# A change to a kernel

A Trainium2 kernel in raw Bass. Each change is traced through the code before it is run; then its result is given, and at the end why.

## The inputs

From the reference program:

~~~python
D_MODEL = 1024
BATCH = 1
SEQ = 2048
DEPTH = 1
DEC_BATCH = 8
DEC_SEQ = 4
PAST_LEN = 2048
PAGE_SIZE = 128
W_GROUP = D_MODEL // 4
D_MIX = 4 * W_GROUP
N_HEADS = 4
HEAD_DIM = W_GROUP // N_HEADS
N_IN_COLS = 9 * W_GROUP
CONV_A = 4
CONV_B = 3
RGLRU_C = 8.0
POOL_WINDOWS = (2, 4, 8, 16)
POOL_BUF = max(POOL_WINDOWS) - 1
POOL_GROUP = W_GROUP // len(POOL_WINDOWS)
D_FF = 4 * D_MODEL
Q_BLOCK = 128
SB_BIAS_INIT = -7.0
ALPHA = (2.0 * DEPTH) ** 0.25
BETA = (8.0 * DEPTH) ** -0.25
LN_EPS = 1e-5
kernel_name = "hybrid_parallel_heads_decode_step"
~~~

The reference program's inputs, by name, type and shape:

~~~text
x_prompt: float32 [1, 2048, 1024]
x_sample: float32 [8, 4, 1024]
cache_k: float32 [1, 160, 128, 4, 64]
cache_v: float32 [1, 160, 128, 4, 64]
state_rglru_h: float32 [1, 8, 256]
state_conv_a: float32 [1, 8, 3, 256]
state_conv_b: float32 [1, 8, 2, 256]
state_pool: float32 [1, 8, 15, 256]
page_table: int32 [8, 16]
ln_in_g: float32 [1024]
ln_in_b: float32 [1024]
w_in: float32 [1, 1024, 2304]
conv_a_w: float32 [1, 4, 256]
conv_a_b: float32 [1, 256]
lru_wa: float32 [1, 4, 64, 64]
lru_ba: float32 [1, 256]
lru_wx: float32 [1, 4, 64, 64]
lru_bx: float32 [1, 256]
lru_lambda: float32 [1, 256]
conv_b_w: float32 [1, 3, 256]
sb_bias: float32 [1, 4]
pool_w: float32 [1, 4, 64, 64]
pool_scale: float32 [1, 256]
w_out: float32 [1, 1024, 1024]
ln1_g: float32 [1, 1024]
ln1_b: float32 [1, 1024]
w_ff1: float32 [1, 1024, 4096]
w_ff2: float32 [1, 4096, 1024]
ln2_g: float32 [1, 1024]
ln2_b: float32 [1, 1024]
~~~

## The kernel

This version passes the check below. Parts that the changes do not touch are left out, as marked.

~~~python
from contextlib import ExitStack, contextmanager
import numpy as np
import concourse.bass as bass
from concourse import mybir
F32 = mybir.dt.float32
F32R = mybir.dt.float32r
I32 = mybir.dt.int32
ACT = mybir.ActivationFunctionType
ALU = mybir.AluOpType
P = 128
D = 1024
KT = D // P
# ... lines 13 to 112 left out
SLOT_AT = {}
for _b, _n in enumerate(SHARE):
    for _j in range(_n):
        SLOT_AT[base_of(_b) + 8 + _j] = ALONE + sum(SHARE[:_b]) + _j
ROWS2 = (1, 2, 4, 6)
KORD = (0, 1, 2, 3, 6, 7, 4, 5)
NEED = (4, 8, 12, 16, 16)
GRP = 4
FIN = NC_IN - GRP
P_STEPS = [(p, b) for b in range(NB) for p in range(GRP)]
P_STEPS += [(p, b) for p in range(GRP, FIN) for b in range(NB)]
P_STEPS += [(p, b) for b in range(NB) for p in range(FIN, NC_IN) if b < NB - 1 or p < NC_IN - 2]
N_P = len(P_STEPS)
P_AT = {pb: j for j, pb in enumerate(P_STEPS)}
FIN_AT = P_AT[FIN, 0]
STG = 4
STORES = [16 * len(range(u, N_P, STG)) for u in range(STG)]
PORD = [(XA, 0), (GA, 0), (XA, 1), (GA, 1), (XB, 0), (GC, 0), (GB, 0), (XP, 0), (XB, 1), (GC, 1), (GB, 1), (XP, 1)] + [
    (g, c) for g in (K, Q, V) for c in (0, 1)]
P_OF = {gc: p for p, gc in enumerate(PORD)}
A_AT = {21 + 3 * n: n for n in range(2 * NB)}
B_AT = {j: n for n, j in enumerate((37, 40, 43, 46, 49, 55, 57, 59, 61, 63))}
D_AT = {j: n for n, j in enumerate((50, 52, 54, 56, 58, 60, 62, 64, 66, 68))}
SPLIT = {16: 4, 17: 5, 24: 6, 29: 7, 34: 8, 39: 9, 44: 10, 49: 11, 54: 12, 59: 13, 64: 14, 66: 15, 67: 16, 69: 17, 84: 18, 86: 19}
SLOT_OF = {14: 0, 15: 3, 16: 2, 17: 1, 18: 2, 19: 0}
FREED = {4: 0, 5: 1, 14: 12, 15: 3, 16: 2, 17: 13, 18: 16, 19: 14}
A_IN = [16 * (2 * (n // 2 + 1) + 2 * len([m for m in range(n % 2, n + 1, 2) if m % NB == NB - 1])) for n in range(2 * NB)]
B_IN = [16 * (3 * (n + 1) + (n + 1) // NB) for n in range(2 * NB)]
D_IN = [16 * (n // 2 + 1 + 2 * len([m for m in range(n % 2, n + 1, 2) if m % NB == NB - 1])) for n in range(2 * NB)]
LASTW = SEQ - (NB - 1) * BLK
SUNITS = 2 * 4 * DECB
K_AT, V_AT = 10, 33
def p_slot(p):
    return p if p < GRP else SLOT_OF.get(p, p % 2)
def last_p_step(p):
    return P_AT[p, NB - 1] if (p, NB - 1) in P_AT else P_AT[p, NB - 2]
def freed_by(p):
    return FREED.get(p, p - 2)
def p_taus(j, half):
    tau = 2 * (j - 78) + 1 + half
    return [tau] if 0 <= tau < ALONE else []
V_AT_STEP = {78: 0, 81: 1, 83: 2}
V_AT_SLOT = {24: 3, 40: 4, 60: 5, 80: 6, 110: 7}
def v_made(h, a):
    return 2 * a + h // 2
def v_tiles_done(tau):
    return len(V_AT_STEP) + len([t for t in V_AT_SLOT if t < tau])
TOPS = [t for t in range(N_UNITS) if SETS[t // 4][0] == SETS[t // 4][2]]
def last_bank(half, m):
    if half == 0:
        return (N_P + N_STEPS - 3 + m) % 3
    return last_bank(0, m - 1) if m else 3
def unit(t):
    v, i = divmod(t, 4)
    c, h, a = SETS[v]
    return v, i, CHW if a < c else (i + 1) * P, a == c
def build(nc, x_all, w_all, pvec, lnp, rows2, gates_a, gates_x, poolw, sbh, sbr, masks, ident_d, ck, cv, ptab,
          st_h, st_a, st_b, st_p, y_out, kv_out, so_out):
    ctx = ExitStack()
    with ctx:
        def sb(name, shape, dt=F32, stack=ctx):
            return stack.enter_context(nc.sbuf_tensor(name, shape, dt))
        def sem(name):
            return ctx.enter_context(nc.semaphore(name))
        proj_d = nc.dram_tensor("proj_scratch", (NC_IN, P, TOK), F32, kind="Internal").ap()
        x1_d = nc.dram_tensor("x1_scratch", (KT, P, TOK), F32, kind="Internal").ap()
        vt_d = nc.dram_tensor("v_scratch", (CH, 2, P, 2, 4 * P), F32, kind="Internal").ap()
        y_d = nc.dram_tensor("mixed_scratch", (KT, P, TOK), F32, kind="Internal").ap()
        PS = ctx.enter_context(nc.psum_tensor("PS", [P, 8, 512], F32))
        ident = sb("ident", [P, P])
        raw = sb("w_raw", [P, 2, KT * P])
        wh = sb("w_hi", [P, 2, KT * P], F32R)
        wl = sb("w_lo", [P, 2, KT * P], F32R)
        pv = sb("pv", [P, 2, NPV])
        ln_gb = sb("ln_gb", [P, 4, KT])
        mask = sb("mask", [P, DECT + 32])
        hs = sb("hs", [P, 2, DECB])
        bias_h = sb("bias_h", [P, NH + 1])
        nbias_h = sb("nbias_h", [P, NH + 1])
        bn = sb("bn", [P, 4, 2, 6])
# ... lines 193 to 198 stand in the diff
        lam = sb("lam", [P, 2, 8])
        so = sb("so", [P, 2, SO_N])
        bmask = sb("bmask", [P, DECB, DECT])
        with ExitStack() as e1:
            xlate = sb("x_late", [P, NB - 2, 2, KT, BLK], F32R, e1)
            stage = sb("stage", [P, STG, BLK], F32, e1)
            xearly = sb("x_early", [P, 2, 2, KT, BLK], F32R, e1)
            with ExitStack() as f:
                whp = [sb("w_hi_2", [P, KT * P], F32R, f)]
                wlp = [sb("w_lo_2", [P, KT * P], F32R, f)]
                whp.append(sb("w_hi_3", [P, KT * P], F32R, f))
                wlp.append(sb("w_lo_3", [P, KT * P], F32R, f))
                rows_a = sb("rows_a", [P, NR, D], F32, f)
                xf = sb("x_full", [P, 4, BLK], F32, f)
            with ExitStack() as f:
                ax = sb("a_x", [P, 2, LASTW + BUFA + DECB * (BUFA + DECT)], F32, f)
                ag = sb("a_gate", [P, 2, BLK], F32, f)
                axc = sb("a_conv", [P, 2, BLK], F32, f)
                ar = sb("a_r", [P, BLK], F32, f)
                ai = sb("a_i", [P, BLK], F32, f)
                aq = sb("a_root", [P, BLK], F32, f)
                at = sb("a_t", [P, BLK], F32, f)
                ah_ = sb("a_state", [P, 2, BLK], F32, f)
                bx = sb("b_x", [P, BUFB + BLK], F32, f)
                bc = sb("b_c", [P, BUFB + BLK], F32, f)
                bg = sb("b_gate", [P, BLK], F32, f)
                bu = sb("b_u", [P, LASTW + BUFB + DECB * (BUFB + DECT)], F32, f)
                bo = sb("b_out", [P, BLK], F32, f)
                dx = sb("d_x", [P, 2, LASTW + BUFP + DECB * (BUFP + DECT)], F32, f)
                d1 = sb("d_sum_a", [P, LASTW + BUFP + DECB * (BUFP + DECT)], F32, f)
                d2 = sb("d_sum_b", [P, LASTW + BUFP + DECB * (BUFP + DECT)], F32, f)
                d5 = sb("d_mean", [P, BLK], F32, f)
                d6 = sb("d_out", [P, BLK], F32, f)
        with ExitStack() as e1:
            sb("x2_and_x3", [P, 2, 2, KT, BLK], F32, e1)
            rows_b = sb("rows_b", [P, NR, D], F32, e1)
            sb("behind_rows_b", [P, P], F32, e1)
            xf2 = sb("x_full_2", [P, 4, BLK], F32, e1)
        def x_hi(b):
            return xearly[:, b, 0, :, :] if b < 2 else xlate[:, b - 2, 0, :, :]
        def x_lo(b):
            return xearly[:, b, 1, :, :] if b < 2 else xlate[:, b - 2, 1, :, :]
        def x_full(b, k, n=1):
            t = xf2 if b < NB - 1 and k >= 4 else xf
            return t[:, k % 4:k % 4 + n, :] if n > 1 else t[:, k % 4, :]
        def x_rows(b):
            return rows_b if b % 2 else rows_a
        def wp_hi(p):
            if p >= NC_IN:
                return w_hi(p - NC_IN)
            return wh[:, p_slot(p), :] if p_slot(p) < 2 else whp[p_slot(p) - 2][:, :]
        def wp_lo(p):
            if p >= NC_IN:
                return w_lo(p - NC_IN)
            return wl[:, p_slot(p), :] if p_slot(p) < 2 else wlp[p_slot(p) - 2][:, :]
        with ExitStack() as e:
            ah = sb("a_hi", [P, KT, BLK], F32R, e)
            al = sb("a_lo", [P, KT, BLK], F32R, e)
            xr = sb("x_residual", [P, KT, BLK], F32, e)
            acc = sb("mlp_sum", [P, KT, BLK], F32, e)
            hh = sb("h_hi", [P, KT, BLK], F32R, e)
            hl = sb("h_lo", [P, KT, BLK], F32R, e)
            hf = sb("h_full", [P, 2, BLK], F32, e)
            ptb = sb("ptb", [1, DECB * NPG], I32, e)
            sb("behind_ptb", [P, 2 * BLK - P], F32, e)
            with ExitStack() as e4:
                khl = sb("k_hi_lo", [P, 2, 2, CHW], F32R, e4)
                vmk = sb("v_made", [P, 2, 4, P], F32R, e4)
                vhl = sb("v_hi_lo", [P, 4, P], F32R, e4)
                qs = sb("q_hi_lo", [P, 2, CHW], F32R, e4)
                nP = sb("n_prompt", [P, 5, CHW + 1], F32, e4)
                sP = sb("s_prompt", [P, 3, CHW], F32, e4)
                wth = sb("wT_hi", [P, 4, CHW], F32R, e4)
                wtl = sb("wT_lo", [P, 4, CHW], F32R, e4)
            with ExitStack() as e4:
                ghl = sb("pages_hi_lo", [P, 2, 2, 4 * 2 * P], F32R, e4)
                sS = sb("s_sample", [P, PAST + SMP], F32, e4)
                kqs = sb("qkv_sample", [P, 6, SMP], F32, e4)
                knw = sb("k_new_hi_lo", [P, 2, 2, SMP], F32R, e4)
                vnw = sb("v_new_hi_lo", [SMP, 2, 2 * P], F32R, e4)
                wnw = sb("w_new_hi_lo", [SMP, DECB, 32], F32R, e4)
                sel = sb("row_pairs", [P, 2, 4, 8], F32, e4)
                ycs = sb("ycs", [P, 2, SMP], F32, e4)
                with ExitStack() as e5:
                    nS = sb("n_sample", [P, PAST + SMP + 1], F32, e5)
                    qw = sb("q_windows", [P, 2368], F32R, e5)
                    zS = sb("z_sample", [P, CHW], F32, e5)
                    with ExitStack() as e6:
                        zlow = sb("z_low_part", [P, CHW], F32, e6)
                    with ExitStack() as e6:
                        qn = sb("q_new_hi_lo", [P, 2, 2, P], F32R, e6)
                with ExitStack() as e5:
                    wsp = sb("wT_sample", [P, NPG, DECB, 32], F32R, e5)
                    yrow = sb("y_rows", [P, 2, 2 * P], F32, e5)
            sb("x0_and_x1", [P, 2, 2, KT, BLK], F32, e)
            whc = sb("w_hi_c", [P, KT * P], F32R, e)
            wlc = sb("w_lo_c", [P, KT * P], F32R, e)
            gb2 = sb("gb2", [P, 2, D], F32, e)
            kst = sb("k_rows", [P, CHW], F32, e)
            qst = sb("q_rows", [P, CHW], F32, e)
            ytm = sb("y_low_part", [HD, CHW], F32, e)
            ych = sb("y_head", [HD, CHW], F32, e)
            with ExitStack() as e3:
                nat3 = sb("nat3", [P, NR, D], F32, e3)
            with ExitStack() as e3:
                pg = sb("pages", [P, RING, 4 * 2 * P], F32, e3)
            with ExitStack() as e3:
                yin = sb("y_block", [P, KT, BLK], F32, e3)
        def w_hi(n):
            return wh[:, n % 3 - 1, :] if n % 3 else whc[:, :]
        def w_lo(n):
            return wl[:, n % 3 - 1, :] if n % 3 else wlc[:, :]
        s_const = sem("const_in")
        s_raw = [sem("raw_in0"), sem("raw_in1")]
        s_wh, s_wl = sem("w_hi_made"), sem("w_lo_made")
        s_xin, s_t1st = [sem("xin_in_a"), sem("xin_in_b")], [sem(f"x1_stored{n}") for n in range(4)]
        s_ve, s_std, s_nmr = sem("var_made"), sem("std_made"), sem("nmr_made")
        s_nat, s_natv = sem("tile_normalised"), sem("tile_normalised_by_vector")
        s_root = sem("root_tried")
        s_xr0 = [sem(f"first_rows_in{n}") for n in range(NR)]
        s_bt = sem("back_transposed")
        s_xh, s_xl = sem("x_hi_made"), sem("x_lo_made")
        s_pst, s_ev1 = sem("proj_step_done"), sem("proj_evacuated")
        s_stg = [sem(f"stage_stored{n}") for n in range(STG)]
        s_act, s_dve = sem("act_own"), sem("dve_own")
        s_ain = [sem("a_inputs_in0"), sem("a_inputs_in1")]
        s_bin = sem("b_inputs_in")
        s_din = [sem("d_inputs_in0"), sem("d_inputs_in1")]
        s_hin = sem("lru_states_in")
        s_mzero = sem("gate_weights_zeroed")
        s_axc, s_agp, s_agev, s_aact, s_amade = sem("a_conv_made"), sem("a_gates_done"), sem("a_gates_evacuated"), sem("a_act_done"), sem("ya_made")
        s_bmade = sem("yb_made")
        s_dmean, s_dgp, s_dev = sem("d_mean_made"), sem("d_product_done"), sem("yd_made")
        s_mst = [sem("ya_stored"), sem("yb_stored"), sem("yd_stored")]
        s_lam = sem("lambda_step")
        s_sodone = sem("states_collected")
        s_bm = sem("bmask_made")
        s_pt = sem("page_table_in")
        s_kqs = sem("sample_qkv_in")
        s_qn = sem("q_new_split")
        s_qw, s_kn, s_nm = sem("q_windows_made"), sem("k_new_split"), sem("new_masked")
        s_vnt, s_vnh, s_vnl = sem("v_new_transposed"), sem("v_new_hi_made"), sem("v_new_lo_made")
        s_pg = [sem(f"pages_in{n}") for n in range(RING)]
# ... lines 342 to 414 left out
        def _(sp):
# ... lines 416 to 440 left out
            const(ident[:, :], ident_d)
# ... lines 442 to 604 left out
            for n in range(N_STEPS):
# ... lines 606 to 623 left out
                if b >= 1 and r - 1 in ROWS2:
                    store_row(b - 1, ROWS2.index(r - 1))
# ... lines 626 to 646 left out
        def _(pe):
            def turn_back(b, k):
# ... lines 649 to 653 left out
                for j in range(NR):
                    ins = pe.transpose(PS[:, 4 + k % 4, j * ROW:(j + 1) * ROW], x_rows(b)[0:ROW, j, k * P:(k + 1) * P],
                                       ident[0:ROW, 0:ROW])
# ... lines 657 to 713 left out
            def turn(t):
# ... lines 715 to 718 left out
                for j in range(w // P):
                    ins = pe.transpose(PS[:, 5 + 2 * (t % 2), j * P:(j + 1) * P], sP[:, t % 3, j * P:(j + 1) * P], ident[:, :])
                ins.then_inc(s_tr, 1)
            def turn_v(m):
# ... lines 723 to 725 left out
                for j in range(4):
                    ins = pe.transpose(PS[:, 4, j * P:(j + 1) * P], vmk[:, 0, j, :].bitcast(F32), ident[:, :])
# ... lines 728 to 754 left out
            def sample_new():
                pe.wait_ge(s_kqs, 96)
                for hp in range(2):
                    ins = pe.transpose(PS[0:SMP, 4, hp * P:(hp + 1) * P], kqs[:, 4 + hp, :], ident[:, :])
# ... lines 759 to 768 left out
            def sample_turn(u):
# ... lines 770 to 774 left out
                for hp in range(2):
                    for g in range(4):
                        ins = pe.transpose(PS[:, 4 + 2 * (u % 2) + hp, g * P:(g + 1) * P],
                                           pg[:, u % RING, g * 2 * P + hp * P:g * 2 * P + (hp + 1) * P], ident[:, :])
# ... lines 779 to 791 left out
            def sample_w_turn(k):
# ... lines 793 to 797 left out
                if k == 0:
                    pe.transpose(PS[0:SMP, 5, 0:P], sS[:, PAST:PAST + SMP], ident[:, :])
                for j in range(4):
                    t = 4 * (3 - k) + j
                    ins = pe.transpose(PS[:, 4 + 2 * (k % 2), j * P:(j + 1) * P], sS[:, t * P:(t + 1) * P], ident[:, :])
# ... lines 803 to 912 left out
            def forward(src, e, j, lnb):
                for k in range(KT):
                    bank = 4 + 2 * (j % 2) + k // 4
                    ins = pe.transpose(PS[0:ROW, bank, (k % 4) * P:(k % 4 + 1) * P], src[:, k, j * ROW:(j + 1) * ROW], ident[:, :])
                ins.then_inc(s_ft, 1)
            def first_half(src):
                for j in range(NR):
                    for k in range(4):
                        ins = pe.transpose(PS[0:ROW, 4 + j, k * P:(k + 1) * P], src[:, k, j * ROW:(j + 1) * ROW], ident[:, :])
                    ins.then_inc(s_fh, 1)
            def second_half(src, done, js=range(NR)):
                for j in js:
                    pe.wait_ge(s_fc, done + j + 1)
                    for k in range(4):
                        ins = pe.transpose(PS[0:ROW, 4 + j, k * P:(k + 1) * P], src[:, 4 + k, j * ROW:(j + 1) * ROW], ident[:, :])
# ... lines 928 to 936 left out
            def norm1_back(b, ks):
                for k in ks:
# ... lines 939 to 945 left out
                    for j in range(NR):
                        ins = pe.transpose(PS[:, 4 + k % 4, j * ROW:(j + 1) * ROW], nat3[0:ROW, j, k * P:(k + 1) * P],
                                           ident[0:ROW, 0:ROW])
# ... lines 949 to 967 left out
            for n in range(N_STEPS):
# ... lines 969 to 978 left out
                if b >= 0:
# ... lines 980 to 988 left out
                    if b >= 1 and r in ROWS2:
                        norm2_row(b - 1, ROWS2.index(r))
# ... lines 991 to 1007 left out
        def _(act):
# ... lines 1009 to 1019 left out
                act.wait_ge(s_ve, b + 1)
                act.activation(std[0:ROW, :], var[0:ROW, :], ACT.Sqrt).then_inc(s_std, 1)
            def block_norm(b):
                act.wait_ge(s_nmr, b + 1)
                for j in (0, 2):
                    row = x_rows(b)[0:ROW, j, :]
                    act.activation(row, row, ACT.Identity, bias=nmr[0:ROW, j:j + 1], scale=rstd[0:ROW, j:j + 1]).then_inc(s_nat, 2)
            def block_back(b, ks):
                for k in ks:
                    if k % 2 == 0:
                        act.wait_ge(s_bt, b * KT + k + 1)
                        place_free(act, s_xl, b, k)
                        act.activation(x_full(b, k), PS[:, 4 + k % 4, 0:BLK], ACT.Identity, bias=ln_gb[:, 1, k:k + 1],
                                       scale=ln_gb[:, 0, k:k + 1]).then_inc(s_xfa, 1)
                        wait_apart(act, s_xfa, b * 4 + k // 2 + 1)
                    else:
                        act.wait_ge(s_xfd, b * 4 + k // 2 + 1)
                    act.activation(x_hi(b)[:, k, :], x_full(b, k), ACT.Copy).then_inc(s_xh, 1)
            def put_out(j):
                act.wait_ge(s_pst, j + 1)
                if j >= STG:
                    act.wait_ge(s_stg[j % STG], 16 * (j // STG))
                act.activation(stage[:, j % STG, :], PS[:, j % 3, 0:BLK], ACT.Copy).then_inc(s_ev1, 1)
            act.wait_ge(s_mzero, 1)
            act.activation(std[0:ROW, :], gsel[0:ROW, 0, 0, 0:NR], ACT.Sqrt).then_inc(s_root, 1)
            wait_apart(act, s_root, 1)
            block_std(0)
            block_norm(0)
            split_hi(0)
            act.wait_ge(s_const, 32)
            block_back(0, range(KT))
            split_hi(1)
            put_out(0)
            split_hi(2)
            put_out(1)
            split_hi(3)
            block_std(1)
            block_norm(1)
            put_out(2)
            block_back(1, range(KT))
            for b in range(1, NB - 1):
                j = b * GRP
                put_out(j - 1)
                put_out(j)
                block_std(b + 1)
                block_norm(b + 1)
                put_out(j + 1)
                block_back(b + 1, range(4))
                put_out(j + 2)
                block_back(b + 1, range(4, KT))
            put_out((NB - 1) * GRP - 1)
            def a_act(n):
                c, b = divmod(n, NB)
                if n:
                    act.wait_ge(s_amade, n)
                act.wait_ge(s_agp, 2 * n + 1)
                act.activation(ar[:, :], PS[:, 6, 0:BLK], ACT.Sigmoid, bias=pv[:, c, PBA:PBA + 1]).then_inc(s_agev, 1)
                act.wait_ge(s_agp, 2 * n + 2)
                act.activation(ai[:, :], PS[:, 7, 0:BLK], ACT.Sigmoid, bias=pv[:, c, PBX:PBX + 1]).then_inc(s_agev, 1)
                wait_apart(act, s_agev, 2 * n + 1)
                act.activation(at[:, :], ar[:, :], ACT.Exp, scale=lam[:, c, 2:3])
                own.op(act.activation(ar[:, :], ar[:, :], ACT.Tanh, scale=lam[:, c, 7:8]))
                act.activation(aq[:, :], ar[:, :], ACT.Sqrt)
                act.wait_ge(s_ain[n % 2], A_IN[n])
                act.activation(ag[:, n % 2, :], ag[:, n % 2, :], ACT.Gelu_apprx_tanh).then_inc(s_aact, 1)
            def d_act(n):
                act.wait_ge(s_dgp, n + 1)
                if n:
                    act.wait_ge(s_mst[2], 16 * n)
                act.activation(d6[:, :], PS[:, 5, 0:BLK], ACT.Copy, bias=0.0, scale=pv[:, n // NB, PSC:PSC + 1]).then_inc(s_dev, 1)
            def round_q(w):
                act.wait_ge(s_qin, 32 * (w + 1))
                if w >= 2:
                    act.wait_ge(s_z, 4 * FIRST[w - 1])
                act.activation(qs[:, w % 2, :], qst[:, :], ACT.Copy).then_inc(s_qhi, 1)
            def round_k(v):
                act.wait_ge(s_kin2, 32 * (v + 1))
                if v >= 2:
                    act.wait_ge(s_z, 4 * (v - 1))
                act.activation(khl[:, v % 2, 0, :], kst[:, :], ACT.Copy).then_inc(s_khi, 1)
# ... lines 1100 to 1105 stand in the diff
                act.wait_ge(s_z, t + 1)
                if t == 0:
                    act.wait_ge(s_pst, P_AT[NC_IN - 1, 1] + 1)
                if t >= 3:
                    act.wait_ge(s_tr, t - 2)
                act.activation(sP[:, t % 3, 0:w], PS[:, 6, 0:w], ACT.Sigmoid, scale=HD ** -0.5, bias=bias_h[:, h:h + 1])
                if t >= 5:
                    act.wait_ge(s_w, t - 4)
                    act.wait_ge(s_car, t)
                act.activation(nP[:, t % 5, 0:w], PS[:, 6, 0:w], ACT.Sigmoid, scale=-HD ** -0.5, bias=nbias_h[:, h:h + 1]).then_inc(s_sn, 1)
            def round_w(t):
                v, i, w, top = unit(t)
                act.wait_ge(s_tr, t + 1)
                if i == 0 and v:
                    act.wait_ge(s_av, v)
                nj = w // P
                act.activation(wth[:, 0:nj, i * P:(i + 1) * P], PS[:, 5 + 2 * (t % 2), 0:w].rearrange("p (j q) -> p j q", q=P),
                               ACT.Copy).then_inc(s_wth, 1)
            def low_part(w):
                act.wait_ge(s_av, FINAL[w] + 1)
                if w:
                    act.wait_ge(s_yc, w)
                act.activation(ytm[:, :], PS[HD:P, 3, :], ACT.Copy).then_inc(s_ylow, 1)
            def attention(tau):
                if 2 <= tau < N_UNITS + 2:
                    round_w(tau - 2)
                if tau < N_UNITS:
                    sigmoids(tau)
                if tau % 4 == 1 and (tau + 3) // 4 in FIRST:
                    round_q(FIRST.index((tau + 3) // 4))
                if tau % 4 == 2 and (tau + 2) // 4 < N_SETS:
                    round_k((tau + 2) // 4)
                if tau in V_AT_SLOT:
                    round_v(V_AT_SLOT[tau])
                if tau % 4 == 2 and (tau - 6) // 4 in FINAL:
                    low_part(FINAL.index((tau - 6) // 4))
            def hi_ahead(n):
                if n >= N_STEPS:
                    return
                if n >= 3:
                    act.wait_ge(s_step, n - 2)
                act.wait_ge(s_raw[n % 2], 16 * (NC_IN // 2 + 1 + n // 2))
                act.activation(w_hi(n), raw[:, n % 2, :], ACT.Copy).then_inc(s_wh, 1)
            def hidden(n):
                kind, b, q, i = step_at(n)
                f = b * FT + q * KT + i
                act.wait_ge(s_step, n + 1)
                if f >= 2:
                    act.wait_ge(s_hl, f - 1)
                if f == 0:
                    act.wait_ge(s_late, 32)
                act.activation(hf[:, f % 2, :], PS[:, (N_P + n) % 3, 0:BLK], ACT.Relu).then_inc(s_r, 1)
                wait_apart(act, s_r, f + 1)
                act.activation(hf[:, f % 2, :], hf[:, f % 2, :], ACT.Square).then_inc(s_hf, 1)
                wait_apart(act, s_hf, f + 1)
                act.activation(hh[:, i, :], hf[:, f % 2, :], ACT.Copy).then_inc(s_hh, 1)
            def late_out(i):
                act.wait_ge(s_step, KT + i + 1)
                act.activation(stage[:, i, :], PS[:, (N_P + KT + i) % 3, 0:BLK], ACT.Copy).then_inc(s_lev, 1)
            def split_y(b, g):
                k = KORD[2 * g]
                act.wait_ge(s_yin2 if k == 4 else s_yin, 16 * (b + 1) if k == 4 else 32 * (b + 1))
                if b:
                    if g < 3:
                        act.wait_ge(s_afree, (b - 1) * 3 + g + 1)
                    else:
                        act.wait_ge(s_step, base_of(b - 1) + 56)
                act.activation(ah[:, k:k + 2, :], yin[:, k:k + 2, :], ACT.Copy).then_inc(s_yh, 1)
            def row_std(e):
                j = e % NR
                act.wait_ge(s_ve, NB + e + 1)
                act.activation(std[0:ROW, j:j + 1], var[0:ROW, j:j + 1], ACT.Sqrt).then_inc(s_std, 1)
            def row_norm(e, n1):
                j = e % NR
                act.wait_ge(s_nmr, NB + n1 + 1)
                bank = 4 + 2 * (j % 2)
                if j == 0:
                    act.wait_ge(s_yl, (n1 // NR + 1) * 4)
                norm(PS[0:ROW, bank:bank + 2, :].rearrange("p a b -> p (a b)"), nat3[0:ROW, j, :], j, j)
            def half_copies(done):
# ... lines 1186 to 1191 left out
                act.wait_ge(s_nmr, NB + n1 + NR)
                for j in range(NR):
                    norm(PS[0:ROW, 4 + j, :], nat3[0:ROW, j, 512:D], j, j)
            def norm1_rows(b, js):
                e = NR * max(0, 2 * b - 1)
                for j in js:
                    row_std(e + j)
                for j in js:
                    row_norm(e + j, b * NR + j)
            def norm1_back(b, ks):
                for k in ks:
                    if k % 2 == 0:
                        act.wait_ge(s_bt, (NB + b) * KT + k + 1)
                        act.activation(xr[:, k, :], PS[:, 4 + k % 4, 0:BLK], ACT.Identity, bias=ln_gb[:, 3, k:k + 1],
                                       scale=ln_gb[:, 2, k:k + 1]).then_inc(s_xfa, 1)
                        wait_apart(act, s_xfa, XFB + b * 4 + k // 2 + 1)
                    else:
                        act.wait_ge(s_xfd, XFB + b * 4 + k // 2 + 1)
                    act.activation(ah[:, k, :], xr[:, k, :], ACT.Copy).then_inc(s_xh, 1)
            def norm2_std(b, j):
                row_std(NR * min(2 * b + 2, 2 * NB - 1) + j)
            def z_low(e):
                act.wait_ge(s_used, 4 * e - 4)
                act.wait_ge(s_zadd, e)
                half = e % 2
                act.activation(zlow[HD * half:HD * half + HD, :], PS[HD - HD * half:P - HD * half, 3, :], ACT.Copy).then_inc(s_zlow, 1)
            def sample_sigmoids(c):
                act.wait_ge(s_zadd, 2 if c < 0 else 4 + 2 * c)
                cols = slice(PAST, PAST + SMP) if c < 0 else slice(c * CHW, (c + 1) * CHW)
                w = SMP if c < 0 else CHW
                act.activation(sS[:, cols], zS[:, 0:w], ACT.Sigmoid, bias=bias_h[:, NH:NH + 1], scale=HD ** -0.5)
                act.activation(nS[:, cols], zS[:, 0:w], ACT.Sigmoid, bias=nbias_h[:, NH:NH + 1], scale=-HD ** -0.5).then_inc(s_sns, 1)
            def pages_hi(u):
                if u < 32:
                    act.wait_ge(s_ktr, u + 1)
                    src = PS[:, 4 + 2 * (u % 2):6 + 2 * (u % 2), :].rearrange("p a b -> p (a b)")
                else:
                    act.wait_ge(s_pg[u % RING], 64 * (u // RING + 1))
                    src = pg[:, u % RING, :]
                if u >= 2:
                    act.wait_ge(s_used, u - 1)
                act.activation(ghl[:, u % 2, 0, :], src, ACT.Copy).then_inc(s_ghi, 1)
            def sample_w_hi(k):
                act.wait_ge(s_wsT, k + 1)
                if k == 0:
                    act.activation(wnw[:, :, 0:16], PS[0:SMP, 5, 0:P].rearrange("p (b r) -> p b r", r=16), ACT.Copy)
                t = 4 * (3 - k)
                act.activation(wsp[:, t:t + 4, :, 0:16], PS[:, 4 + 2 * (k % 2), :].rearrange("p (j b r) -> p j b r", b=DECB, r=16),
                               ACT.Copy).then_inc(s_wsh, 1)
            def sample_rows(b):
                act.wait_ge(s_vac, b + 1)
                act.activation(yrow[32 * (b % 4):32 * (b % 4) + 32, b // 4, :], PS[0:32, 3 + 3 * (b % 2), 0:2 * P], ACT.Copy).then_inc(s_yrow, 1)
            def sample(r):
                if r == K_AT - 1:
                    act.wait_ge(s_vnt, 1)
                    act.activation(vnw[:, 0, :], PS[0:SMP, 4, 0:2 * P], ACT.Copy).then_inc(s_vnh, 1)
                if r == K_AT:
                    sample_sigmoids(-1)
                for u in range(2 * (r - K_AT), 2 * (r - K_AT) + 2):
                    if 0 <= u < 32:
                        pages_hi(u)
                if r - K_AT >= 2 and (r - K_AT - 2) % 2 == 0 and (r - K_AT - 2) // 2 < 8:
                    z_low(2 + (r - K_AT - 2) // 2)
                if r - K_AT >= 5 and (r - K_AT - 5) % 4 == 0 and (r - K_AT - 5) // 4 < 4:
                    sample_sigmoids((r - K_AT - 5) // 4)
                if 0 <= r - (K_AT + 19) < 4:
                    sample_w_hi(r - (K_AT + 19))
                for m in range(2 * (r - V_AT), 2 * (r - V_AT) + 2):
                    if 0 <= m < 32:
                        pages_hi(32 + m)
                if r - V_AT >= 2 and (r - V_AT - 2) % 2 == 0 and (r - V_AT - 2) // 2 < DECB:
                    sample_rows((r - V_AT - 2) // 2)
            for j in range((NB - 1) * GRP, N_P):
                if j == NB * GRP:
                    act.wait_ge(s_const, CONST_ALL)
                    act.wait_ge(s_lam, 1)
                    own.up(act.activation(lam[:, :, 1], lam[:, :, 0], ACT.Exp, scale=-1.0))
                    act.wait_ge(s_lam, 2)
                    own.up(act.activation(lam[:, :, 3], lam[:, :, 2], ACT.Ln))
                    act.wait_ge(s_lam, 3)
# ... lines 1272 to 1277 stand in the diff
                    for tau in p_taus(j, half):
                        attention(tau)
                put_out(j)
                if j in SPLIT:
                    split_hi(SPLIT[j])
                if j >= N_P - 3:
                    split_y(0, j - (N_P - 3))
                if j in A_AT:
                    a_act(A_AT[j])
                if j - 1 in D_AT:
                    d_act(D_AT[j - 1])
            hi_ahead(2)
            split_y(0, 3)
            for n in range(N_STEPS + 1):
                b, r = divmod(n - PRE, STEPS_B)
                if 0 <= b < NB - 1 and r == 56:
                    split_y(b + 1, 3)
                if n and step_at(n - 1)[0] == "up":
                    hidden(n - 1)
                if n and step_at(n - 1)[0] == "late":
                    late_out(n - 1 - KT)
                if b == 3:
                    sample(r)
                if n:
                    hi_ahead(n + 2)
                if n in SLOT_AT:
                    attention(SLOT_AT[n])
                b, r = divmod(n - PRE, STEPS_B)
                if n == KT - 3:
                    act.wait_ge(s_yl, 4)
                    half_copies(0)
                    act.activation(std[0:ROW, :], ident[0:ROW, 0:NR], ACT.Sqrt).then_inc(s_root, 1)
                    wait_apart(act, s_root, 2)
                if n == KT:
                    half_norms(0, 0)
                if n == KT + 1:
# ... lines 1314 to 1319 stand in the diff
                if b >= 0 and n < N_STEPS:
                    if b < NB - 1 and r == 55:
                        for g in range(3):
                            split_y(b + 1, g)
                    if b < NB - 1 and r in (65, 67):
                        norm1_rows(b + 1, (r - 65, r - 64))
                    if b < NB - 1 and r in (69, 70, 71):
                        norm1_back(b + 1, (2 * r - 138, 2 * r - 137))
                    if b >= 1 and r == 0:
# ... lines 1329 to 1334 stand in the diff
        @block.vector
        def _(dve):
            own = Tally(dve, s_dve)
            def split_lo(p):
                dve.wait_ge(s_wh, p + 1)
                dve.tensor_tensor(wp_lo(p), raw[:, p % 2, :], wp_hi(p).bitcast(F32), ALU.subtract).then_inc(s_wl, 1)
            def block_var(b):
                if b:
                    dve.wait_ge(s_xin[b % 2], 16 * NR * (b // 2 + b % 2))
                for j in range(NR):
                    if b == 0:
                        dve.wait_ge(s_xr0[j], 16)
                    for h in range(2):
                        ins = dve.bn_stats(bn[0:ROW, j, h, :], x_rows(b)[0:ROW, j, h * 512:(h + 1) * 512])
                own.up(ins)
                own.sync()
                if b:
                    dve.wait_ge(s_nmr, b)
                for j in range(NR):
                    ins = dve.bn_aggr(mv[0:ROW, j, :], bn[0:ROW, j, :, :])
                own.up(ins)
                own.sync()
                if b:
                    dve.wait_ge(s_std, b)
                dve.tensor_scalar(var[0:ROW, :], mv[0:ROW, :, 1], EPS, None, ALU.add).then_inc(s_ve, 1)
            def block_nmr(b):
                dve.wait_ge(s_std, b + 1)
                if b:
                    dve.wait_ge(s_nat, NR * b)
                own.up(dve.reciprocal(rstd[0:ROW, :], std[0:ROW, :]))
                own.sync()
                dve.scalar_tensor_tensor(out=nmr[0:ROW, :], in0=mv[0:ROW, :, 0], scalar=-1.0, in1=rstd[0:ROW, :], op0=ALU.mult,
                                         op1=ALU.mult).then_inc(s_nmr, 1)
                dve.wait_ge(s_nmr, b + 1)
                for j in (1, 3):
                    row = x_rows(b)[0:ROW, j, :]
                    dve.tensor_scalar(row, row, rstd[0:ROW, j:j + 1], nmr[0:ROW, j:j + 1], ALU.mult, ALU.add).then_inc(s_natv, 1)
            def block_back(b, ks):
                for k in ks:
                    if k % 2:
                        dve.wait_ge(s_bt, b * KT + k + 1)
                        place_free(dve, s_xh, b, k)
                        dve.tensor_scalar(x_full(b, k), PS[:, 4 + k % 4, 0:BLK], ln_gb[:, 0, k:k + 1], ln_gb[:, 1, k:k + 1],
                                          ALU.mult, ALU.add).then_inc(s_xfd, 1)
                        for d in (k - 1, k):
                            dve.wait_ge(s_xh, b * KT + d + 1)
                            dve.tensor_tensor(x_lo(b)[:, d, :], x_full(b, d), x_hi(b)[:, d, :].bitcast(F32), ALU.subtract).then_inc(s_xl, 1)
            dve.memset(gsel[:, :, :, :], 0.0).then_inc(s_mzero, 1)
            block_var(0)
            block_nmr(0)
            split_lo(0)
            dve.wait_ge(s_const, 32)
            block_back(0, range(KT))
            split_lo(1)
            split_lo(2)
            block_var(1)
            block_nmr(1)
            split_lo(3)
            for b in range(NB - 1):
                if b:
                    block_nmr(b + 1)
                block_back(b + 1, range(KT))
                if b + 2 < NB:
                    block_var(b + 2)
            def op(ins):
                own.up(ins)
                own.sync()
            split_lo(4)
            split_lo(5)
            dve.wait_ge(s_const, CONST_ALL)
            for m in s_t1st:
                dve.wait_ge(m, 16 * NB)
            op(dve.tensor_scalar(nbias_h[:, :], bias_h[:, :], -1.0, None, ALU.mult))
            for b in range(DECB):
                ins = dve.tensor_copy(bmask[:, b, :], mask[:, 0:DECT])
            ins.then_inc(s_bm, 1)
            L = lambda n: lam[:, :, n]
            lamv = pv[:, :, PLAM]
            op(dve.tensor_scalar(L(4), lamv, -1.0, None, ALU.mult))
            dve.tensor_tensor(L(0), lamv, L(4), ALU.max).then_inc(s_lam, 1)
# ... lines 1415 to 1721 left out
            def sample_new(part):
# ... lines 1723 to 1751 left out
                if part == 3:
# ... lines 1753 to 1755 left out
                    ones = ident[:, :].rearrange("p (b h q s) -> p h q b s", b=4, h=2, q=2)
# ... lines 1757 to 1851 left out
            for n in range(N_STEPS + 1):
# ... lines 1853 to 1881 left out
                if b >= 0 and n < N_STEPS:
# ... lines 1883 to 1891 left out
                    if b >= 1 and r in ROWS2:
                        norm2_row(b - 1, ROWS2.index(r))
# ... lines 1894 to 2058 left out
~~~

## The check

Each version is built for the chip and then run in the instruction-level simulator with its race detector on. The run must end, and the outputs must be finite and agree with the reference within bounds. A version can fail by a data race, a semaphore race, a deadlock, NaN or inf, wrong values, a read of memory that it has not written, or a refusal by the build. The simulator fills memory that was never written with NaN and refuses most reads of bytes that still belong to an earlier tile. The race detector takes semaphore waits and drains, with what follows from them, as order. Queue order serves between TensorE's matmuls and transposes, except in the row-tile case below; on another engine it does not order a compute instruction's write after an earlier compute instruction's read, whatever the distance. It also counts as data races, when nothing orders them, two engines on one PSUM bank and 32-partition quadrant, reads included; two matmuls from different row tiles of one tiling mode into one bank and quadrant; and two Pool instructions in which different Q7 cores both read or both write the same 16 partitions, the cores being counted from each operand's start partition. A wait on an engine's compute instruction covers its earlier compute instructions. Most reads of SBUF or PSUM bytes last written under another tensor's name are refused, padding included.

## Change 1, to the kernel above

~~~diff
--- before.py
+++ after.py
@@ -193,6 +193,7 @@
         mv = sb("mv", [P, 4, 2])
         var = sb("var", [P, 4])
         std = sb("std", [P, 4])
+        tried = sb("sigmoid_tried", [P, 8], F32)
         rstd = sb("rstd", [P, 4])
         nmr = sb("nmr", [P, 4])
         gsel = sb("gsel", [P, 2, 3, P])
@@ -1100,6 +1101,8 @@
             def round_v(m):
                 act.wait_ge(s_vtr, m + 1)
                 act.activation(vmk[:, :, :, 0:HD], PS[:, 4, :].rearrange("p (j h d) -> p h j d", h=2, d=HD), ACT.Copy).then_inc(s_vhi, 1)
+            def load_sigmoid(i):
+                act.activation(tried[:, i:i + 1], ident[:, i:i + 1], ACT.Sigmoid)
             def sigmoids(t):
                 v, i, w, top = unit(t)
                 c, h, a = SETS[v]
@@ -1272,6 +1275,7 @@
                 if j == FIN_AT + 7:
                     round_q(0)
                     round_k(0)
+                    load_sigmoid(0)
                 for half in range(2):
                     if half and j in V_AT_STEP:
                         round_v(V_AT_STEP[j])
@@ -1314,6 +1318,7 @@
                     norm1_back(0, range(4))
                 if n == PRE:
                     norm1_back(0, range(4, KT))
+                    load_sigmoid(1)
                 if n == N_STEPS - 3:
                     act.wait_ge(s_out, 16 * NR * (NB - 1))
                     half_copies(NR)
@@ -1329,6 +1334,8 @@
                         norm1_back(b, (6, 7))
                     if b >= 1 and r in ROWS2:
                         norm2_std(b - 1, ROWS2.index(r))
+                        if r == ROWS2[-1]:
+                            load_sigmoid(1 + b)
             for js in ((0, 1), (2, 3)):
                 act.wait_ge(s_ve, NB + NR * (2 * NB - 1) + js[1] + 1)
                 act.activation(std[0:ROW, js[0]:js[1] + 1], var[0:ROW, js[0]:js[1] + 1], ACT.Sqrt).then_inc(s_std, 2)
~~~

### Trace

1. Hunks in order.
- Hunk 1: adds `tried`, [P, 8] F32, 32 bytes a partition, on the outer stack between `std` and `rstd`.
- Hunk 2: adds `load_sigmoid(i)`, a ScalarE activation that reads `ident[:, i:i+1]` and writes `tried[:, i:i+1]`. No semaphore, no PSUM.
- Hunk 3: call with i=0 at `j == FIN_AT + 7`, after `round_q(0)` and `round_k(0)`.
- Hunk 4: call with i=1 at `n == PRE`, after `norm1_back(0, range(4, KT))`.
- Hunk 5: call with i=1+b at `r == ROWS2[-1]`, inside `b >= 1 and r in ROWS2`, after `norm2_std`.

2. Sizes. `x_late` holds NB-2 blocks. 2048 + 32 tokens, with B_AT and D_AT having 10 entries for 2*NB, give NB=5 and BLK=416. PORD has 18 entries, so NC_IN=18 and FIN=14.

3. Space. Is there room for 32 bytes?
- The widest branch is `e`: six tensors of 13312 = 79872; `hf` 3328; `ptb` plus its padding about 3328; `x0_and_x1` 53248; `whc`, `wlc` 8192; `gb2` 8192; four 512-column tensors 8192 (CHW taken as 512, as one bank suggests); `nat3` 16384. Sum 180736.
- The outer stack: `ident` 512, `raw`/`wh`/`wl` 24576, `gsel` 3072, and 856 for `ln_gb`, `mask`, `hs`, the two biases, `bn`, `mv`, four 16-byte statistics, `lam` and `bmask`. Sum 29016.
- Total 209752, plus `pv` and `so`, whose widths are left out, and assuming `pg` is no wider than `nat3`. Against about 208 KiB (about 212,800) that leaves about 3,000. With `so` near 9*21 columns (1512 bytes) and `pv` a few hundred, well over a kilobyte remains. The exact total cannot be formed, but 32 bytes is small beside it.

4. Does the shift break an overlay? `tried` sits on the outer stack, below every `e`, `e1` and `f` tensor, so all of them move by one amount. For instance `stage` begins 79872 past the start of `e1`, and `hf` 79872 past the start of `e`; both move together. Names that shared bytes before still share the same ones. 32 bytes also keeps 4-byte element alignment.

5. Operand legality. Both operands are SBUF fp32 `[P, 1]` views with dim 0 as partitions; ScalarE reads and writes SBUF. Sigmoid takes an immediate scale, and the input is 0 or 1, so the result is finite (0.5 or about 0.73). Nothing reads it.

6. Who writes `ident` before the first read? `const(ident[:, :], ident_d)` loads it by DMA. P_STEPS has 4*5=20, then 10*5=50 steps, so FIN_AT=70 and N_P=70+16+2=88. Call 0 is at j=77, in `range((NB - 1) * GRP, N_P)` = 16..87. In that same loop at j=20 stands `act.wait_ge(s_const, CONST_ALL)`, 57 trips earlier. The body of `const` is left out; its name and CONST_ALL put the load under that wait. No printed line writes `ident` afterwards; Vector's `ones = ident[:, :].rearrange(...)` makes a view whose use is left out. PE's and ScalarE's reads of it do not conflict, as it is SBUF.

7. Can two writes to `tried` meet without order, or an index pass 8? Call 0 writes column 0. Call at `n == PRE` (b=0, r=0) writes column 1. The last hunk runs once per b at r=6: b=1 gives column 2, b=2 column 3, b=4 column 5. The five steady blocks give b at most 4. All columns are distinct and below 8, so there is neither WAW nor overflow. The call at b=0, which would reuse column 1, is excluded by `b >= 1`.

8. Neighbours on ScalarE at call 0: `round_k(0)` writes `khl` with `s_khi`, and then the loop over `half` calls `attention`. `load_sigmoid` touches neither `qs`, `khl`, `sP` nor `nP`. At call 1: `norm1_back` writes `xr` and `ah`; disjoint. At the last: `row_std` writes `std[0:ROW, j:j+1]` with `s_std`; `tried` lies beside `std` but is a separate tensor, and `std` was [P, 4], so columns do not run over.

9. Semaphores. No increment or wait is added, so A_IN-like counts, `own` (only `own.up`/`own.op` calls move it) and `s_root` (1, then 2) keep their values. The added instruction brings no wait and no increment of its own, so it can form no cycle.

10. Activation tables. Table switches come in more often around Sqrt and Sigmoid. The Trainium skill's ScalarE page says the back end places a load before every activation that needs one, so a later Sqrt or Copy keeps its function; only timing moves.

11. Weighing. The riskiest new access is the read of `ident` at j=77, closed by `act.wait_ge(s_const, CONST_ALL)` at j=20. The one residue is the unformed space total, with 32 bytes of growth. The forecast is that the version passes with unchanged outputs.

Verdict before the run: it passes the check (chance of passing: 95 in 100).

### Result

The version passed the check.

## Why change 1 passed

A near version read memory that it had not written, or went out of bounds:

~~~text
RuntimeError: Attempt to read data for sbuf tensor x_late (id: 26) accessed memory that's potentially conflicting with
  - sigmoid_tried (line 174, 
~~~

From that version to this one:

~~~diff
--- before.py
+++ after.py
@@ -194,4 +194,5 @@
         var = sb("var", [P, 4])
         std = sb("std", [P, 4])
+        tried = sb("sigmoid_tried", [P, 8], F32)
         rstd = sb("rstd", [P, 4])
         nmr = sb("nmr", [P, 4])
@@ -257,5 +258,4 @@
             xr = sb("x_residual", [P, KT, BLK], F32, e)
             acc = sb("mlp_sum", [P, KT, BLK], F32, e)
-            tried = sb("sigmoid_tried", [P, 8], F32, e)
             hh = sb("h_hi", [P, KT, BLK], F32R, e)
             hl = sb("h_lo", [P, KT, BLK], F32R, e)
~~~

The easiest place to break this was the home of `tried`. In the near version it stood as `sb("sigmoid_tried", [P, 8], F32, e)` between `acc` and `hh`. Stack `e` reuses the bytes of `e1`. Four tensors of 13312 bytes precede it, so it began 53248 bytes in. `x_late` begins `e1` and holds 26624 bytes a block, so those bytes are the start of `x_hi(4)`.

`load_sigmoid(0)` writes column 0 at j = 77. Steps (14, 4) and (15, 4) are j = 86 and 87, and they project block 4. Their matmul lines are left out, so they are the likely readers. The message names the pair `x_late` and `sigmoid_tried`. By the check's own rule, most reads of bytes last written under another tensor's name are refused, and this one was.

In this version `tried = sb("sigmoid_tried", [P, 8], F32)` takes the default `stack=ctx`, which stays open throughout, so no later tensor shares those bytes. All of `e`, `e1` and `f` lie above it and shift together, so `hf` still starts where `stage` does, 79872 bytes in. The new read of `ident` at j = 77 follows `act.wait_ge(s_const, CONST_ALL)` at j = 20. Columns 0 to 5 are each written once and never read.

On a chip. No chip run of this version is shown, and a pass in the simulator leaves that open.

The trace in hindsight. The forecast was right. Step 4 decided it: `tried` lies on the outer stack, below every overlaid tensor, and the overlays keep their relative places. The near version's message confirms that this placement was the real risk. The last step ranks the read of `ident` as riskiest, but the near version failed on placement. Step 10's claim that table switches come more often does not hold for call 0: it stands just before `attention(0)`, which `p_taus` also puts at j = 77 and which needs Sigmoid anyway, so that call only brings the load forward. The verdict does not rest on it. The recount agrees: 180736 + 29016 = 209752, leaving about 3,000 bytes before `pv` and `so`; N_P = 88, FIN_AT = 70, 57 trips from j = 20 to j = 77. Step 3 rested on guessed widths of `so` and `pv` and an assumed width of `pg`; the build's acceptance settles that it fits. Step 6 rested on the left-out body of `const`; the pass settles that doubt too.

To carry over. When a small scratch tensor is added to a kernel whose stacks overlay one another, compute its byte offset in the stack and see which tensor of the other stack is still to be read at the moment of each write. A tensor used in both phases belongs on the stack that is never reused, unless the tensors that share its bytes are out of use from its first use to its last.
